# A change to a kernel

A Trainium2 kernel in raw Bass. Each change is traced through the code before it is run; then its result is given, and at the end why.

## The inputs

From the reference program:

~~~python
D_MODEL = 1024
BATCH = 1
SEQ = 256
DEPTH = 2
CHUNK = 64
Q_BLOCK = 128
D_FF = 2816
C_CONV = 512
CONV_WIDTH = 31
N_HEADS = 8
NOPE_DIM = 64
ROPE_DIM = 32
QK_DIM = NOPE_DIM + ROPE_DIM
V_DIM = 64
Q_LORA = 256
KV_LORA = 256
ROPE_THETA = 10000.0
EPS = 1e-6
D_IN = 2 * C_CONV + Q_LORA + KV_LORA + ROPE_DIM + 2 * D_MODEL
kernel_name = 'hybrid_conformer_mla_gated'
_drawn_inputs = setup_inputs
def setup_inputs(seed: int = 0) -> dict:
    key = jax.random.key(seed)
    ks = jax.random.split(key, 32)
    def nrm(k, shape, fan_in):
        return jax.random.normal(k, shape, jnp.float32) * fan_in ** -0.5
    def gain(k, shape):
        return 1.0 + 0.05 * jax.random.normal(k, shape, jnp.float32)
    def small(k, shape, s):
        return s * jax.random.normal(k, shape, jnp.float32)
    x = jax.random.normal(ks[0], (BATCH, SEQ, D_MODEL), jnp.float32)
    offset = jax.random.randint(ks[1], (BATCH, 1), 0, 1024, dtype=jnp.int32)
    positions = offset + jnp.arange(SEQ, dtype=jnp.int32)[None, :]
    return {
        'x': x,
        'positions': positions,
        'ffn1_norm': gain(ks[2], (DEPTH, D_MODEL)),
        'ffn1_w_gate': nrm(ks[3], (DEPTH, D_MODEL, D_FF), D_MODEL),
        'ffn1_w_up': nrm(ks[4], (DEPTH, D_MODEL, D_FF), D_MODEL),
        'ffn1_w_down': nrm(ks[5], (DEPTH, D_FF, D_MODEL), D_FF),
        'mix_norm': gain(ks[6], (DEPTH, D_MODEL)),
        'w_in': nrm(ks[7], (DEPTH, D_MODEL, D_IN), D_MODEL),
        'gate_bias': small(ks[8], (DEPTH, 2, D_MODEL), 0.1),
        'conv_w': nrm(ks[9], (DEPTH, CONV_WIDTH, C_CONV), CONV_WIDTH),
        'conv_b': small(ks[10], (DEPTH, C_CONV), 0.02),
        'conv_ln_g': gain(ks[11], (DEPTH, C_CONV)),
        'conv_ln_b': small(ks[12], (DEPTH, C_CONV), 0.02),
        'w_conv_out': nrm(ks[13], (DEPTH, C_CONV, D_MODEL), C_CONV),
        'cq_norm': gain(ks[14], (DEPTH, Q_LORA)),
        'ckv_norm': gain(ks[15], (DEPTH, KV_LORA)),
        'w_uq': nrm(ks[16], (DEPTH, Q_LORA, N_HEADS * QK_DIM), Q_LORA),
        'w_ukv': nrm(ks[17], (DEPTH, KV_LORA, N_HEADS * (NOPE_DIM + V_DIM)), KV_LORA),
        'q_norm': gain(ks[18], (DEPTH, QK_DIM)),
        'k_norm': gain(ks[19], (DEPTH, QK_DIM)),
        'w_mla_out': nrm(ks[20], (DEPTH, N_HEADS * V_DIM, D_MODEL), N_HEADS * V_DIM),
        'w_out': nrm(ks[21], (DEPTH, D_MODEL, D_MODEL), D_MODEL),
        'ffn2_norm': gain(ks[22], (DEPTH, D_MODEL)),
        'ffn2_w_gate': nrm(ks[23], (DEPTH, D_MODEL, D_FF), D_MODEL),
        'ffn2_w_up': nrm(ks[24], (DEPTH, D_MODEL, D_FF), D_MODEL),
        'ffn2_w_down': nrm(ks[25], (DEPTH, D_FF, D_MODEL), D_FF),
    }
def setup_inputs(seed=0):
    import zlib
    import numpy as np
    out = dict(_drawn_inputs(seed))
    spreads = {}
    factors = {'gate_bias': 3.198,
     'conv_b': 2.993,
     'conv_ln_b': 6.404,
     'cq_norm': 8.0,
     'ckv_norm': 7.192,
     'q_norm': 8.0,
     'k_norm': 8.0}
    for name, (base, spread) in spreads.items():
        noise = np.random.default_rng([zlib.crc32(name.encode()), seed]).standard_normal(out[name].shape)
        drawn = base * np.exp(spread * noise) if base else spread * noise
        out[name] = __import__('jax').numpy.asarray(drawn.astype(out[name].dtype))
    for name, factor in factors.items():
        out[name] = (out[name] * factor).astype(out[name].dtype)
    return out
~~~

## The kernel

This version passes the check below. Parts that the changes do not touch are left out, as marked.

~~~python
from contextlib import ExitStack
import numpy as np
import concourse.bass as bass
from concourse import mybir
ALU = mybir.AluOpType
ACT = mybir.ActivationFunctionType
AX = mybir.AxisListType
F32 = mybir.dt.float32
F32R = mybir.dt.float32r
BF16 = mybir.dt.bfloat16
I32 = mybir.dt.int32
P = 128
DEPTH = 2
D = 1024
SEQ = 256
TT = SEQ // P
# ... lines 17 to 20 left out
C = 512
CT = C // P
W = 31
H = 8
NOPE, ROPE, VD = 64, 32, 64
QK = NOPE + ROPE
# ... lines 27 to 32 left out
EPS = 1e-6
SCALE = float(QK) ** -0.5
MASKED = -1e30
UNIT = 4 * PR
RAW = 3
RING = 6
LEAD = 5
U_FFN = 3 * NCH
U_MIX = 24
U_LAYER = 2 * U_FFN + U_MIX
# ... lines 43 to 53 stand in the diff
V_W = 0
V_CB = CT * W
V_LG = V_CB + CT
V_LB = V_LG + CT
# ... lines 58 to 60 left out
V_N = V_QK + 2
# ... lines 62 to 75 left out
def trunk(nc, a):
    with ExitStack() as ctx:
        def sb(name, shape, dt=F32):
            return ctx.enter_context(nc.sbuf_tensor(name, shape, dt))
        def sem(name):
            return ctx.enter_context(nc.semaphore(name))
        raw = sb("raw", [P, RAW, UNIT])
        whi = sb("whi", [P, RING, UNIT], F32R)
        wlo = sb("wlo", [P, RING, UNIT], F32R)
# ... lines 85 to 92 left out
        ktok = sb("ktok", [P, TT, H, QK])
        vtok = sb("vtok", [P, TT, H, VD])
        cu = sb("cu", [P, CT, W - 1 + SEQ])
        cacc = sb("cacc", [P, CT, SEQ])
        qkT = sb("qkT", [P, 2, 2 * SEQ])
        pT = sb("pT", [P, 2, 3 * P])
        bias = sb("bias", [P, C])
# ... lines 100 to 102 left out
        vec = sb("vec", [P, V_N])
# ... lines 104 to 107 left out
        small = sb("small", [P, 96 + TT * ROPE])
        expo = sb("expo", [P, 1])
        zero = sb("zero", [P, C], BF16)
        ss = small[:, 0:2]
        ms = small[:, 2:4]
        rs = small[:, 4:6]
        ss4 = small[:, 6:10]
        rs4 = small[:, 10:14]
# ... lines 116 to 124 stand in the diff
        gu = gates[:, 1, 0:TT * FC].rearrange("p (t f) -> p t f", t=TT)
        pr = gates[:, :, 2 * D - PR:2 * D]
        junk = gates[:, :, 0:H * QK]
        qtok = htok[:, 0:TT * H * QK].rearrange("p (t h d) -> p t h d", t=TT, h=H)
        otok = gain[:, :].rearrange("p (t n) -> p t n", t=TT)
# ... lines 130 to 132 left out
        prob = tail.rearrange("p (t k) -> p t k", t=TT)
        csq = cu[:, :, W - 1:W - 1 + SEQ]
        bank = ctx.enter_context(nc.psum_tensor("bank", [P, 8, 512], F32))
        raw_landed = [sem(f"raw_landed{i}") for i in range(RAW)]
        whi_ready = sem("whi_ready")
        wlo_ready = sem("wlo_ready")
# ... lines 139 to 165 left out
        pr_ready = sem("pr_ready")
        kr_ready = sem("kr_ready")
# ... lines 168 to 173 left out
        lat_lo = sem("lat_lo")
        tanh_ready = sem("tanh_ready")
        cu_ready = sem("cu_ready")
        q_done = sem("q_done")
        kv_done = sem("kv_done")
        q_ready = sem("q_ready")
# ... lines 180 to 182 left out
        qk_ms = sem("qk_ms")
        qk_rs = sem("qk_rs")
        qk_norm = sem("qk_norm")
        pool_step = sem("pool_step")
        gate_done = sem("gate_done")
        gate_sum = sem("gate_sum")
        gate_ready = sem("gate_ready")
        qkt_done = sem("qkt_done")
# ... lines 191 to 197 stand in the diff
        pt_ready = sem("pt_ready")
        pv_done = sem("pv_done")
        o_ready = sem("o_ready")
# ... lines 201 to 203 left out
        tap = sem("tap")
# ... lines 205 to 229 left out
        def unit_waits(eng, l, u):
            eng.wait_ge(wlo_ready, l * U_LAYER + u + (RAW + 1))
        def unit_released(eng, l, u):
            eng.wait_ge(unit_free, l * U_LAYER + u + (RING + 1))
# ... lines 234 to 237 left out
        def per_norm_half(l, n, t, h):
            return l * (6 * TT) + ((n * TT + t) * 2 + h + 1)
        def slot(u, n):
# ... lines 241 to 246 stand in the diff
            with eng.Fori(0, (NCH - 3) // 2) as i:
                pair(i * 2 + 1, 1)
                pair(i * 2 + 2, 2)
            last()
        @block.sync
        def _(sp):
            def place(l, u, u0, pairs):
                sp.wait_ge(wlo_ready, l * U_LAYER + u + 1)
                for dst, src in pairs:
                    sp.dma_start(dst, src).then_inc(raw_landed[slot(u0, RAW)], 16)
# ... lines 257 to 269 left out
            def load_gain(l, n):
                sp.wait_ge(h_ready, l * (3 * TT) + (n * TT + 1))
                sp.dma_start(gain[:, :], norms[n][bass.ds(l, 1), :].to_broadcast([P, D])).then_inc(gain_landed, 16)
# ... lines 273 to 293 left out
            with sp.Fori(0, DEPTH) as l:
# ... lines 295 to 297 left out
                sp.dma_start(vec[:, :], a["vec"][l]).then_inc(vec_landed, 16)
                for n, w in enumerate((a["q_norm"], a["k_norm"])):
                    sp.dma_start(qkg[:, n, :], w[bass.ds(l, 1), NOPE:QK].to_broadcast([P, ROPE])).then_inc(vec_landed, 16)
                for h in range(2):
                    block_of(l, UM + M_PR + h, a["w_in"], 4 * h * P, 4, O1, PR)
                def conv_units(base, j):
# ... lines 304 to 312 stand in the diff
                for h in range(2):
                    block_of(l, UM + M_MLA + h, a["w_mla_out"], 2 * h * P, 2, 0, D)
                for h in range(2):
                    block_of(l, UM + M_CO + h, a["w_conv_out"], 2 * h * P, 2, 0, D)
# ... lines 317 to 325 left out
        def _(pool):
# ... lines 327 to 332 left out
            def root(out, in_):
                return nc.gpsimd.tensor_tensor(out, in_, expo[:, :].to_broadcast([P, out.shape[-1]]), ALU.pow)
            def norm(l, n):
                for t in range(TT):
                    pool.wait_ge(ms_ready, per_norm(l, n, t))
                    root(rs[:, t:t + 1], ms[:, t:t + 1]).then_inc(rs_ready, 1)
            with pool.Fori(0, DEPTH) as l:
# ... lines 340 to 382 left out
                root(rs4, ss4).then_inc(pr_rs, 1)
                pool.wait_ge(vec_landed, (l + 1) * 48)
                pool.wait_ge(trig_ready, (l + 1) * 2)
                pool.wait_ge(pr_ready, (l + 1) * 2)
# ... lines 387 to 391 left out
                def seen():
# ... lines 393 to 409 left out
                for t in range(TT):
                    step(nc.gpsimd.tensor_tensor(qtok[:, t, :, NOPE:QK], qtok[:, t, :, NOPE:QK],
                                                 qkg[:, 0:1, :].to_broadcast([P, H, ROPE]), ALU.mult))
                seen()
                rotate(qtok[:, :, :, NOPE:NOPE + HALF], qtok[:, :, :, NOPE + HALF:QK],
# ... lines 415 to 424 stand in the diff
        @block.tensor
        def _(pe):
            def products(out, lhs, rhs, start, stop, skip=False):
                (lh, ll), (rh, rl) = lhs, rhs
                nc.tensor.matmul(out, lh, rh, start=start, stop=False, skip_group_check=skip)
                nc.tensor.matmul(out, lh, rl, start=False, stop=False, skip_group_check=skip)
                return nc.tensor.matmul(out, ll, rh, start=False, stop=stop, skip_group_check=skip)
# ... lines 432 to 437 left out
            def gT(k, t):
                return gThi[:, k, t * P:(t + 1) * P], gTlo[:, k, t * P:(t + 1) * P]
            def wt(u0, n, k, row, cols):
                return view(whi, u0, n, k)[:, row, cols], view(wlo, u0, n, k)[:, row, cols]
# ... lines 442 to 454 left out
            def ffn(l, f):
                n = 2 * f
                def gate_up(c, c0, t):
                    if not isinstance(c, int) or c > 0:
                        pe.wait_ge(gu_ready, per_ffn(l, f, c - 1, t))
                    for h in range(2):
                        if isinstance(c, int) and c == 0:
                            pe.wait_ge(nlo, per_norm_half(l, n, t, h))
                        if t == 0:
                            unit_waits(pe, l, unit_gu(f, c, h))
# ... lines 465 to 534 left out
            def conv_in(l, j, base, b0, between=None):
                for g in range(2):
                    u = UM + base + g
                    unit_waits(pe, l, u)
                    for ct in range(2):
                        if between and (g, ct) == (1, 0):
                            between(l)
                        for k in range(KD):
                            ins = products(bank[:, b0 + g, ct * SEQ:(ct + 1) * SEQ],
                                           wt(u, 2048, KD, k, slice(ct * P, (ct + 1) * P)), hT(k),
                                           start=(k == 0), stop=(k == KD - 1))
                    ins.then_inc(unit_free, 1)
            def head_turn(l, h):
                if h == 0:
                    pe.wait_ge(pool_step, (l + 1) * N_ROT)
                    pe.wait_ge(qk_norm, (l + 1) * 2)
                else:
                    pe.wait_ge(qkt_ready, l * (2 * H) + 2 * h)
                for j, tok in enumerate((qtok, ktok)):
                    for t in range(TT):
                        o = j * SEQ + t * P
                        ins = nc.tensor.transpose(bank[0:QK, 4, o:o + P], tok[:, t, h, :], ident[:, :])
                ins.then_inc(qkt_done, 1)
            def head_scores(l, h):
                pe.wait_ge(qkt_ready, l * (2 * H) + 2 * h + 2)
                if h:
                    pe.wait_ge(max_ready, l * (2 * H) + 2 * h)
                q = qkT[0:QK, h % 2, :]
                nc.tensor.matmul(bank[:, 5, 0:P], q[:, 0:P], q[:, SEQ:SEQ + P], start=True, stop=True)
                nc.tensor.matmul(bank[:, 5, P:3 * P], q[:, P:2 * P], q[:, SEQ:2 * SEQ], start=True,
                                 stop=True).then_inc(s_done, 1)
            def head_probs(l, h):
                pe.wait_ge(exp_ready, l * H + h + 1)
                if h:
                    pe.wait_ge(pt_ready, l * H + h)
                nc.tensor.transpose(bank[:, 6, 0:P], prob[:, 0, 0:P], ident[:, :])
                nc.tensor.transpose(bank[:, 6, P:2 * P], prob[:, 1, 0:P], ident[:, :])
                nc.tensor.transpose(bank[:, 6, 2 * P:3 * P], prob[:, 1, P:2 * P], ident[:, :]).then_inc(pt_done, 1)
            def head_values(l, h):
                pe.wait_ge(pt_ready, l * H + h + 1)
# ... lines 575 to 583 stand in the diff
                    if i in between:
                        between[i]()
                    if t == 0:
                        unit_waits(pe, l, u + i)
# ... lines 588 to 594 left out
                    elif i == units - 1:
                        ins.then_inc(done, 1)
            def mean(l):
                pe.wait_ge(tap, (l + 1) * N_TAP)
# ... lines 599 to 603 left out
            def mixer(l):
                for t in range(TT):
                    norm(l, 1, t)
                    for h in range(2):
                        u = UM + M_PR + h
                        if t == 0:
                            unit_waits(pe, l, u)
                        pe.wait_ge(nlo, per_norm_half(l, 1, t, h))
                        for k in range(4):
                            for m in range(2):
                                ins = products(bank[:, 2 * t + m, 0:PR // 2], hT(4 * h + k, t),
                                               wt(u, 4 * PR, 4, k, slice(m * PR // 2, (m + 1) * PR // 2)),
                                               start=(h == 0 and k == 0), stop=(h == 1 and k == 3))
                        if t == 1:
                            ins.then_inc(unit_free, 1)
# ... lines 619 to 635 stand in the diff
                    if t == 0:
                        unit_waits(pe, l, UM + M_UKV)
                        pe.wait_ge(lat_lo, l * 4 + 4)
# ... lines 639 to 667 stand in the diff
                                           start=(kh == 0 and k == 0), stop=(kh == 1 and k == 3))
                        if t == 1:
# ... lines 670 to 686 stand in the diff
                for t in range(TT):
                    if t == 0:
                        pe.wait_ge(o_ready, (l + 1) * H)
                    for k in range(4):
                        ins = nc.tensor.transpose(bank[:, 4 + t, k * P:(k + 1) * P], otok[:, t, k * P:(k + 1) * P],
# ... lines 692 to 725 left out
            pe.sem_inc(unit_free, RING)
# ... lines 727 to 734 left out
        def _(act):
            def split(l, u0, turns=0):
                n = (l * (U_LAYER // RAW) + turns + (u0 // RAW + 1)) * 32
                act.wait_ge(raw_landed[slot(u0, RAW)], n)
                act.wait_ge(unit_free, l * U_LAYER + turns * RAW + (u0 + 1))
                nc.scalar.activation(whi[:, slot(u0, RING), 0:USED[u0]], raw[:, slot(u0, RAW), 0:USED[u0]],
                                     ACT.Copy).then_inc(whi_ready, 1)
            def norm_squares(l, n, t):
# ... lines 743 to 745 left out
                nc.scalar.activation(htok[:, t * D:(t + 1) * D], x[:, t, :], ACT.Square,
                                     accum_out=ss[:, t:t + 1]).then_inc(sq_ready, 1)
# ... lines 748 to 802 left out
            def mixer(l):
                s = iter(range(UM + LEAD, UM + U_MIX + LEAD))
                def one():
                    split(l, next(s))
                def load_bias(g):
                    act.dma_start(bias[:, :], a["gate_bias"][l, g // 2:g // 2 + 1, (g % 2) * C:(g % 2 + 1) * C]
                                  .to_broadcast([P, C])).then_inc(bias_landed, 16)
# ... lines 810 to 813 left out
                for t in range(TT):
# ... lines 815 to 819 left out
                    nc.scalar.activation(pr[:, t, :].rearrange("p (m n) -> p m n", m=2),
                                         bank[:, 2 * t:2 * t + 2, 0:PR // 2], ACT.Copy).then_inc(pr_ready, 1)
                    act.wait_ge(pr_ready, l * 2 + t + 1)
                    for j in range(2):
                        nc.scalar.activation(junk[:, t, j * QL:(j + 1) * QL], pr[:, t, j * QL:(j + 1) * QL], ACT.Square,
                                             accum_out=ss4[:, 2 * t + j:2 * t + j + 1]).then_inc(pr_sq, 1)
                one()
                one()
                act.wait_ge(vec_landed, (l + 1) * 48)
                for j in range(2):
                    act.wait_ge(lat_tr, l * 2 + j + 1)
# ... lines 831 to 864 stand in the diff
                                             ACT.Copy).then_inc(kv_ready, 1)
                    act.wait_ge(pool_step, l * N_ROT + 7)
                    nc.scalar.activation(ktok[:, t, 1:H, NOPE:QK],
                                         ktok[:, t, 0:1, NOPE:QK].to_broadcast([P, H - 1, ROPE]),
                                         ACT.Copy).then_inc(kr_ready, 1)
# ... lines 870 to 872 left out
                for t in range(TT):
                    nc.scalar.activation(squares[:, t, :, NOPE:QK],
                                         krope[:, t:t + 1, :].to_broadcast([P, H, ROPE]), ACT.Square)
                nc.scalar.activation(squares[:, :, :, 0:NOPE], ktok[:, :, :, 0:NOPE],
# ... lines 877 to 882 stand in the diff
                        nc.scalar.activation(qkT[0:QK, h % 2, j * SEQ:(j + 1) * SEQ],
# ... lines 884 to 895 stand in the diff
                    nc.scalar.activation(pT[:, h % 2, :], bank[:, 6, 0:3 * P], ACT.Copy).then_inc(pt_ready, 1)
                def gate_tanh(g):
                    for t in range(TT):
                        act.wait_ge(gate_sum, l * 8 + (g * 2 + t + 1))
                        o = gates[:, t, g * C:(g + 1) * C]
                        nc.scalar.activation(o, o, ACT.Tanh, scale=0.5).then_inc(gate_ready, 1)
                    if g < 3:
                        load_bias(g + 1)
# ... lines 904 to 926 stand in the diff
                for t in range(TT):
                    act.wait_ge(ot_done, l * 2 + t + 1)
                    nc.scalar.activation(hThi[:, 0:4, t * P:(t + 1) * P],
                                         bank[:, 4 + t, :].rearrange("p (k n) -> p k n", k=4),
                                         ACT.Copy).then_inc(ot_hi, 1)
                gate_tanh(3)
                one()
                act.dma_start(gain[:, :], norms[2][bass.ds(l, 1), :].to_broadcast([P, D])).then_inc(gain_landed, 16)
                load_tables(ACT.Silu, 89)
                act.wait_ge(ln_ready, l + 1)
                for ct in range(CT):
                    nc.scalar.activation(cacc[:, ct, :], cacc[:, ct, :], ACT.Silu,
                                         scale=vec[:, V_LG + ct:V_LG + ct + 1],
                                         bias=vec[:, V_LB + ct:V_LB + ct + 1]).then_inc(act_silu, 1)
                act.wait_ge(act_silu, (l + 1) * CT)
                nc.scalar.activation(gThi[:, :, :], cacc[:, :, :], ACT.Copy).then_inc(c_hi, 1)
                one()
                one()
                for t in range(TT):
                    for h in range(2):
                        act.wait_ge(yt_done, l * 4 + t * 2 + h + 1)
                        nc.scalar.activation(hThi[:, 4 * h:4 * h + 4, t * P:(t + 1) * P],
                                             bank[:, 2 * t + h, :].rearrange("p (k n) -> p k n", k=4),
                                             ACT.Copy).then_inc(yt_hi, 1)
# ... lines 951 to 958 left out
            act.dma_start(x[:, 1, :], a["x"][0, P:SEQ, :]).then_inc(x_landed[1], 16)
# ... lines 960 to 974 left out
        def _(dve):
            def split(l, u0, turns=0):
                dve.wait_ge(whi_ready, l * U_LAYER + turns * RAW + (u0 + 1))
# ... lines 978 to 1000 left out
            def residual(l, stage, t, b0, u_last):
# ... lines 1002 to 1005 left out
                nc.vector.scalar_tensor_tensor(out=x[:, t, :], in0=bank[:, b0:b0 + 2, :].rearrange("p b n -> p (b n)"),
                                               scalar=0.5, in1=x[:, t, :], op0=ALU.mult,
                                               op1=ALU.add).then_inc(x_new, 1)
            def ffn(l, f):
                def mul(c, t):
# ... lines 1011 to 1013 left out
                    nc.vector.tensor_tensor(gu[:, t, :], sgate[:, t, :], bank[:, 4 + t, FC:2 * FC],
                                            ALU.mult).then_inc(gu_ready, 1)
# ... lines 1016 to 1053 left out
            def mixer(l):
                s = iter(range(UM + LEAD, UM + U_MIX + LEAD))
                done = [0]
                seen = {}
# ... lines 1058 to 1068 stand in the diff
                        if k == 0:
                            ins = nc.vector.tensor_scalar(o, i, w, None, ALU.mult)
                        else:
                            ins = nc.vector.scalar_tensor_tensor(out=o, in0=i, scalar=w, in1=o, op0=ALU.mult,
# ... lines 1073 to 1079 stand in the diff
                    for _ in range(n):
                        now = [w for ct, w in work.items() if w and ct // 2 < len(ready)][:2]
                        if now:
                            conv(*now[turn[0] % len(now)].pop(0))
                            turn[0] += 1
                ready = []
                def conv_gate(j, b0):
                    dve.wait_ge(tanh_ready, l * 2 + j + 1)
                    nc.vector.scalar_tensor_tensor(out=cu[:, 2 * j:2 * j + 2, W - 1:W - 1 + SEQ],
                                                   in0=cacc[:, 2 * j:2 * j + 2, :], scalar=1.0,
                                                   in1=bank[:, b0, :].rearrange("p (c n) -> p c n", c=2),
                                                   op0=ALU.add, op1=ALU.mult).then_inc(cu_ready, 1)
                    dve.wait_ge(cu_ready, l * 2 + j + 1)
                    ready.append(j)
                dve.wait_ge(pr_sq, (l + 1) * 4)
                nc.vector.tensor_scalar(ss4, ss4, 1.0 / QL, EPS, ALU.mult, ALU.add).then_inc(pr_ms, 1)
                dve.wait_ge(pr_rs, l + 1)
                lat = pr[:, :, 0:QL + KVL].rearrange("p t (j n) -> p t j n", j=2)
                nc.vector.tensor_tensor(lat, lat, rs4.rearrange("p (t j) -> p t j", t=2).unsqueeze(3)
                                        .to_broadcast([P, TT, 2, QL]), ALU.mult).then_inc(pr_norm, 1)
                one()
                dve.wait_ge(vec_landed, (l + 1) * 48)
                for j in range(2):
                    dve.wait_ge(lat_hi, l * 4 + 2 * j + 2)
                    for k in range(2):
                        nc.vector.scalar_tensor_tensor(out=gTlo[:, 2 * j + k, :],
                                                       in0=bank[:, 6 + j, k * SEQ:(k + 1) * SEQ],
                                                       scalar=vec[:, V_CQ + 2 * j + k:V_CQ + 2 * j + k + 1],
# ... lines 1108 to 1157 stand in the diff
                    for t in range(TT):
                        if t == 0:
                            dve.wait_ge(gate_done, l * 4 + g + 1)
                            dve.wait_ge(bias_landed, l * 64 + 16 * (g + 1))
                        else:
# ... lines 1163 to 1190 stand in the diff
                nc.vector.tensor_tensor(cacc[:, :, :], cacc[:, :, :],
                                        bank[:, 3:4, 0:SEQ].to_broadcast([P, CT, SEQ]),
                                        ALU.subtract).then_inc(xc_ready, 1)
                head_out(H - 1)
# ... lines 1195 to 1200 left out
                def gated(t, half, b0, ready_sem):
                    o = gates[:, t, half * D:(half + 1) * D]
                    nc.vector.scalar_tensor_tensor(out=o, in0=o, scalar=1.0,
                                                   in1=bank[:, b0:b0 + 2, :].rearrange("p b n -> p (b n)"),
                                                   op0=ALU.add, op1=ALU.mult).then_inc(ready_sem, 1)
                dve.wait_ge(var_done, l + 1)
                nc.vector.tensor_scalar(ms, bank[:, 6, SEQ:SEQ + TT], EPS, None, ALU.add).then_inc(lnv_ready, 1)
                dve.wait_ge(lnr_ready, l + 1)
                for t in range(TT):
                    nc.vector.tensor_scalar(diag[:, t, :], ident[:, :], rs[:, t:t + 1], float(C), ALU.mult,
                                            ALU.mult).then_inc(diag_ready, 1)
                dve.wait_ge(lnb_done, l + 1)
# ... lines 1213 to 1218 stand in the diff
                gated(0, 1, 2, ym_ready)
                dve.wait_ge(c_hi, l + 1)
                rest(gTlo[:, :, :], cacc[:, :, :], gThi[:, :, :]).then_inc(c_lo, 1)
                nc.vector.memset(small[:, 90:91], 0.0).then_inc(vec_used, 1)
# ... lines 1223 to 1226 left out
                for t in range(TT):
# ... lines 1228 to 1234 left out
                    for h in range(2):
                        o = gates[:, t, h * C:(h + 1) * C]
                        nc.vector.tensor_tensor(o, o, gates[:, t, D + h * C:D + (h + 1) * C],
                                                ALU.add).then_inc(y_ready, 1)
# ... lines 1239 to 1252 left out
            dve.sem_inc(wlo_ready, RAW)
# ... lines 1254 to 1285 left out
def kernel(**inputs):
# ... lines 1287 to 1291 left out
    taps = np.asarray(inputs["conv_w"]).reshape(DEPTH, W, CT, P).transpose(0, 3, 2, 1).reshape(DEPTH, P, CT * W)
# ... lines 1293 to 1305 left out
~~~

## The check

Each version is built for the chip and then run in the instruction-level simulator with its race detector on. The run must end, and the outputs must be finite and agree with the reference within bounds. A version can fail by a data race, a semaphore race, a deadlock, NaN or inf, wrong values, a read of memory that it has not written, or a refusal by the build. The simulator fills memory that was never written with NaN and refuses most reads of bytes that still belong to an earlier tile.

## Change 1, to the kernel above

~~~diff
--- before.py
+++ after.py
@@ -43,11 +43,12 @@
 UB = (0, U_FFN + U_MIX)
 UM = U_FFN
 assert U_LAYER % RING == 0 and U_LAYER % RAW == 0
-M_PR, M_C01, M_C23, M_UQ, M_UKV, M_G, M_MLA, M_CO, M_WO = 0, 2, 4, 6, 7, 8, 16, 18, 20
+M_PR, M_C01, M_UQ, M_UKV, M_C23, M_G, M_MLA, M_CO, M_WO = 0, 2, 4, 5, 6, 8, 16, 18, 20
 USED = [2048] * U_LAYER
 USED[UM + M_PR] = USED[UM + M_PR + 1] = 4 * PR
 USED[UM + M_UQ] = 2 * H * QK
-EARLY_TAPS = (14, 8, 8)
+EARLY_TAPS = (10, 8)
+POOL_FIRST, POOL_LAST = UM + 11, UM + 20
 N_TAP = CT * (W + 1)
 N_ROPE = 36
 N_ROT = 15
@@ -116,9 +117,8 @@
         ssqk = small[:, 14:46]
         rsqk = small[:, 46:78]
         krope = small[:, 96:96 + TT * ROPE].rearrange("p (t d) -> p t d", t=TT)
-        qscale = ssqk[:, 0:16]
-        mx = small[:, 78:80]
-        nmx = small[:, 80:82]
+        neg_qscale = ssqk[:, 0:16]
+        neg_max = small[:, 80:82]
         psum_h = small[:, 82:84]
         rsum = (small[:, 84:86], small[:, 86:88])
         sgate = gates[:, 0, 0:TT * FC].rearrange("p (t f) -> p t f", t=TT)
@@ -191,7 +191,6 @@
         qkt_ready = sem("qkt_ready")
         s_done = sem("s_done")
         max_ready = sem("max_ready")
-        nmx_ready = sem("nmx_ready")
         exp_ready = sem("exp_ready")
         rsum_ready = sem("rsum_ready")
         pt_done = sem("pt_done")
@@ -241,6 +240,10 @@
             return u % n
         def view(t, u0, n, k):
             return t[:, slot(u0, RING), 0:n].rearrange("p (k n) -> p k n", k=k)
+        def q_pieces(t):
+            if t == 0:
+                return (bank[:, 0, :], 0, 512), (bank[:, 1, 0:256], 512, H * QK)
+            return (bank[:, 1, 256:512], 0, 256), (bank[:, 2, :], 256, H * QK)
         block = ctx.enter_context(nc.Block())
         def chunks(eng, f, first, pair, last):
             first()
@@ -304,9 +307,9 @@
                     for g in range(2):
                         block_of(l, UM + base + g, a["w_in"], 0, KD, g * C + j * 256, 256)
                 conv_units(M_C01, 0)
-                conv_units(M_C23, 1)
                 block_of(l, UM + M_UQ, a["w_uq"], 0, 2, 0, H * QK)
                 block_of(l, UM + M_UKV, a["w_ukv"], 0, 2, 0, H * (NOPE + VD))
+                conv_units(M_C23, 1)
                 for g in range(4):
                     for h in range(2):
                         block_of(l, UM + M_G + 2 * g + h, a["w_in"], 4 * h * P, 4, O4 + g * C, C)
@@ -415,10 +418,16 @@
                        *(cossin[:, i].unsqueeze(2).to_broadcast([P, TT, H, HALF]) for i in range(2)),
                        rot[:, 0], rot[:, 1])
                 assert steps == N_ROT
-                pool.wait_ge(qk_ms, l * 2 + 1)
-                root(rsqk[:, 0:16], ssqk[:, 0:16]).then_inc(qk_rs, 1)
                 pool.wait_ge(qk_ms, l * 2 + 2)
                 root(rsqk[:, 16:32], ssqk[:, 16:32]).then_inc(qk_rs, 1)
+                root(rsqk[:, 0:16], ssqk[:, 0:16]).then_inc(qk_rs, 1)
+                unit_waits(pool, l, POOL_FIRST - 1)
+                for u in range(POOL_FIRST, POOL_LAST + 1):
+                    n = USED[u]
+                    pool.wait_ge(whi_ready, l * U_LAYER + u + 1)
+                    nc.gpsimd.tensor_tensor(wlo[:, slot(u, RING), 0:n], raw[:, slot(u, RAW), 0:n],
+                                            whi[:, slot(u, RING), 0:n].bitcast(F32),
+                                            ALU.subtract).then_inc(wlo_ready, 1)
                 pool.wait_ge(lnv_ready, l + 1)
                 root(rs, ms).then_inc(lnr_ready, 1)
                 norm(l, 2)
@@ -575,9 +584,10 @@
                 if h:
                     pe.wait_ge(o_ready, l * H + h)
                 p = pT[:, h % 2, :]
-                nc.tensor.matmul(bank[:, 7, 0:VD], p[:, 0:P], vtok[:, 0, h, :], start=True, stop=True)
-                nc.tensor.matmul(bank[:, 7, VD:2 * VD], p[:, P:2 * P], vtok[:, 0, h, :], start=True, stop=False)
-                nc.tensor.matmul(bank[:, 7, VD:2 * VD], p[:, 2 * P:3 * P], vtok[:, 1, h, :], start=False,
+                o = bank[:, 5, 3 * P:3 * P + 2 * VD]
+                nc.tensor.matmul(o[:, 0:VD], p[:, 0:P], vtok[:, 0, h, :], start=True, stop=True)
+                nc.tensor.matmul(o[:, VD:2 * VD], p[:, P:2 * P], vtok[:, 0, h, :], start=True, stop=False)
+                nc.tensor.matmul(o[:, VD:2 * VD], p[:, 2 * P:3 * P], vtok[:, 1, h, :], start=False,
                                  stop=True).then_inc(pv_done, 1)
             def rows_out(l, u, units, lhs, t, b0, done, between={}):
                 for i in range(units):
@@ -619,17 +629,14 @@
                         elif h == 1:
                             ins.then_inc(pr_done, 1)
                 conv_in(l, 0, M_C01, 4, between=latents_turn)
-                pe.wait_ge(pr_ready, (l + 1) * 2)
-                conv_in(l, 1, M_C23, 0)
                 for t in range(TT):
                     if t == 0:
                         unit_waits(pe, l, UM + M_UQ)
                         pe.wait_ge(lat_lo, l * 4 + 2)
-                        pe.wait_ge(cu_ready, l * 2 + 2)
+                        pe.wait_ge(pr_ready, (l + 1) * 2)
                     for k in range(2):
-                        for m in range(2):
-                            ins = products(bank[:, 2 * t + m, 0:4 * QK], gT(k, t),
-                                           wt(UM + M_UQ, 2 * H * QK, 2, k, slice(m * 4 * QK, (m + 1) * 4 * QK)),
+                        for b, c0, c1 in q_pieces(t):
+                            ins = products(b, gT(k, t), wt(UM + M_UQ, 2 * H * QK, 2, k, slice(c0, c1)),
                                            start=(k == 0), stop=(k == 1))
                     ins.then_inc(unit_free if t else q_done, 1)
                 for t in range(TT):
@@ -639,29 +646,29 @@
                         pe.wait_ge(cu_ready, l * 2 + 1)
                     for k in range(2):
                         for m in range(2):
-                            ins = products(bank[:, 4 + 2 * t + m, :], gT(2 + k, t),
+                            ins = products(bank[:, 3 + 2 * t + m, :], gT(2 + k, t),
                                            wt(UM + M_UKV, 2048, 2, k, slice(m * 512, (m + 1) * 512)),
                                            start=(k == 0), stop=(k == 1))
                     ins.then_inc(unit_free if t else kv_done, 1)
+                pe.wait_ge(q_ready, (l + 1) * 4)
+                conv_in(l, 1, M_C23, 0)
                 for u8 in range(8):
                     g, kh = u8 // 2, u8 % 2
                     b0 = 2 if g % 2 == 0 else 0
                     u = UM + M_G + u8
                     if u8 == 0:
                         pe.wait_ge(kv_ready, l * 8 + 8)
-                    if u8 > 1:
-                        head_turn(l, u8 - 1)
+                    else:
+                        head_turn(l, u8)
                     for t in range(TT):
-                        if u8 == 1 and t == 1:
+                        if u8 == 0 and t == 1:
                             head_turn(l, 0)
                         if t == 0:
                             unit_waits(pe, l, u)
                         if kh == 0:
-                            if g == 0:
-                                pe.wait_ge(q_ready, l * 4 + 4)
-                            elif g == 1:
-                                pe.wait_ge(q_ready, l * 4 + 2)
-                            else:
+                            if g == 1:
+                                pe.wait_ge(cu_ready, l * 2 + 2)
+                            elif g > 1:
                                 pe.wait_ge(gate_sum, l * 8 + ((g - 2) * 2 + t + 1))
                         for k in range(4):
                             ins = products(bank[:, b0 + t, :], hT(4 * kh + k, t), wt(u, 2048, 4, k, slice(0, 512)),
@@ -670,17 +677,14 @@
                             ins.then_inc(unit_free, 1)
                         elif kh == 1:
                             ins.then_inc(gate_done, 1)
-                        if t == 0 and u8 > 1:
-                            head_probs(l, u8 - 2)
-                        if (t == 0 and u8 > 1) or (t == 1 and u8 == 1):
-                            head_scores(l, u8 - 1)
-                        if t == 0 and u8 == 7:
-                            head_turn(l, H - 1)
-                    if u8 >= 2:
-                        head_values(l, u8 - 2)
-                head_scores(l, H - 1)
-                head_probs(l, H - 2)
-                head_values(l, H - 2)
+                        if t == 0 and u8:
+                            head_probs(l, u8 - 1)
+                            head_scores(l, u8)
+                        if t == 1:
+                            if u8:
+                                head_values(l, u8 - 1)
+                            else:
+                                head_scores(l, 0)
                 head_probs(l, H - 1)
                 mean(l)
                 head_values(l, H - 1)
@@ -831,34 +835,29 @@
                     for k in range(2):
                         nc.scalar.activation(gThi[:, 2 * j + k, :], bank[:, 6 + j, k * SEQ:(k + 1) * SEQ], ACT.Copy,
                                              scale=vec[:, V_CQ + 2 * j + k:V_CQ + 2 * j + k + 1]).then_inc(lat_hi, 1)
+                one()
                 unit_released(act, l, UM + M_C01 + 1)
                 nc.scalar.activation(cacc[:, 0:2, :].rearrange("p c n -> p (c n)"), bank[:, 5, :], ACT.Tanh,
                                      scale=0.5).then_inc(tanh_ready, 1)
                 one()
-                one()
-                unit_released(act, l, UM + M_C23 + 1)
-                nc.scalar.activation(cacc[:, 2:4, :].rearrange("p c n -> p (c n)"), bank[:, 1, :], ACT.Tanh,
-                                     scale=0.5).then_inc(tanh_ready, 1)
-                one()
                 for t in range(TT):
                     if t == 0:
                         act.wait_ge(q_done, l + 1)
                     else:
                         unit_released(act, l, UM + M_UQ)
-                    for m in range(2):
-                        nc.scalar.activation(qtok[:, t, 4 * m:4 * m + 4, :].rearrange("p h d -> p (h d)"),
-                                             bank[:, 2 * t + m, 0:4 * QK], ACT.Copy).then_inc(q_ready, 1)
+                    for b, c0, c1 in q_pieces(t):
+                        nc.scalar.activation(qtok[:, t, :, :].rearrange("p h d -> p (h d)")[:, c0:c1], b,
+                                             ACT.Copy).then_inc(q_ready, 1)
                 act.wait_ge(q_ready, (l + 1) * 4)
                 nc.scalar.activation(junk, qtok.rearrange("p t h d -> p t (h d)"),
                                      ACT.Square).then_inc(qk_sq, 1)
-                one()
                 for t in range(TT):
                     if t == 0:
                         act.wait_ge(kv_done, l + 1)
                     else:
                         unit_released(act, l, UM + M_UKV)
                     for m in range(2):
-                        kv = bank[:, 4 + 2 * t + m, :].rearrange("p (h d) -> p h d", h=4)
+                        kv = bank[:, 3 + 2 * t + m, :].rearrange("p (h d) -> p h d", h=4)
                         nc.scalar.activation(ktok[:, t, 4 * m:4 * m + 4, 0:NOPE], kv[:, :, 0:NOPE],
                                              ACT.Copy).then_inc(kv_ready, 1)
                         nc.scalar.activation(vtok[:, t, 4 * m:4 * m + 4, :], kv[:, :, NOPE:NOPE + VD],
@@ -877,6 +876,11 @@
                                      ACT.Square).then_inc(qk_sq, 1)
                 one()
                 one()
+                unit_released(act, l, UM + M_C23 + 1)
+                nc.scalar.activation(cacc[:, 2:4, :].rearrange("p c n -> p (c n)"), bank[:, 1, :], ACT.Tanh,
+                                     scale=0.5).then_inc(tanh_ready, 1)
+                one()
+                one()
                 def head_copy(h):
                     act.wait_ge(qkt_done, l * H + h + 1)
                     for j in range(2):
@@ -884,12 +888,10 @@
                                              bank[0:QK, 4, j * SEQ:(j + 1) * SEQ], ACT.Copy,
                                              scale=vec[0:QK, V_QK + j:V_QK + j + 1]).then_inc(qkt_ready, 1)
                 def head_exp(h):
-                    act.wait_ge(nmx_ready, l * H + h + 1)
-                    nc.scalar.activation(prob[:, 0, 0:P], prob[:, 0, 0:P], ACT.Exp, bias=nmx[:, 0:1],
-                                         scale=qscale[:, h:h + 1],
+                    act.wait_ge(max_ready, l * (2 * H) + 2 * h + 2)
+                    nc.scalar.activation(prob[:, 0, 0:P], prob[:, 0, 0:P], ACT.Exp, bias=neg_max[:, 0:1], scale=-1.0,
                                          accum_out=psum_h[:, 0:1])
-                    nc.scalar.activation(prob[:, 1, :], prob[:, 1, :], ACT.Exp, bias=nmx[:, 1:2],
-                                         scale=qscale[:, H + h:H + h + 1],
+                    nc.scalar.activation(prob[:, 1, :], prob[:, 1, :], ACT.Exp, bias=neg_max[:, 1:2], scale=-1.0,
                                          accum_out=psum_h[:, 1:2]).then_inc(exp_ready, 1)
                 def head_probs(h):
                     act.wait_ge(pt_done, l * H + h + 1)
@@ -904,23 +906,17 @@
                 def load_tables(function, column):
                     nc.scalar.activation(small[:, column:column + 1], expo[:, :], function)
                 load_tables(ACT.Exp, 88)
-                for u8 in range(8):
-                    if u8 >= 1 and u8 != 2:
-                        head_copy(u8 - 1)
+                one()
+                head_copy(0)
+                for u8 in range(1, 8):
                     if u8 == 1:
                         head_exp(0)
-                        head_copy(1)
+                    head_copy(u8)
                     one()
-                    if u8 >= 2:
-                        head_probs(u8 - 2)
-                    if u8 % 2 == 0 and u8:
+                    head_probs(u8 - 1)
+                    if u8 % 2 == 0:
                         gate_tanh(u8 // 2 - 1)
-                    if u8 == 7:
-                        head_copy(H - 1)
-                    if u8 > 1:
-                        head_exp(u8 - 1)
-                head_probs(H - 2)
-                head_exp(H - 1)
+                    head_exp(u8)
                 head_probs(H - 1)
                 act.wait_ge(xc_ready, l + 1)
                 nc.scalar.activation(csq, cacc[:, :, :], ACT.Square).then_inc(csq_ready, 1)
@@ -1058,11 +1054,13 @@
                 def one():
                     split(l, next(s))
                 def conv(ct, k):
-                    if ct in seen:
-                        dve.wait_ge(tap, l * N_TAP + seen[ct])
-                    o = cacc[:, ct, :]
+                    half = ct % 2
+                    if half in seen:
+                        dve.wait_ge(tap, l * N_TAP + seen[half])
+                    o = bank[:, 7, half * SEQ:(half + 1) * SEQ]
                     if k == W:
-                        ins = nc.vector.tensor_scalar(o, o, 0.5, vec[:, V_CB + ct:V_CB + ct + 1], ALU.mult, ALU.add)
+                        ins = nc.vector.tensor_scalar(cacc[:, ct, :], o, 0.5, vec[:, V_CB + ct:V_CB + ct + 1], ALU.mult,
+                                                      ALU.add)
                     else:
                         i = cu[:, ct, k:k + SEQ]
                         w = vec[:, V_W + ct * W + k:V_W + ct * W + k + 1]
@@ -1073,7 +1071,7 @@
                                                                  op1=ALU.add)
                     ins.then_inc(tap, 1)
                     done[0] += 1
-                    seen[ct] = done[0]
+                    seen[half] = done[0]
                 work = {ct: [(ct, k) for k in range(W + 1)] for ct in range(CT)}
                 turn = [0]
                 def taps(n):
@@ -1108,50 +1106,55 @@
                                                        in1=gThi[:, 2 * j + k, :].bitcast(F32), op0=ALU.mult,
                                                        op1=ALU.subtract).then_inc(lat_lo, 1)
                 one()
+                one()
                 conv_gate(0, 4)
+                dve.wait_ge(lat_lo, (l + 1) * 4)
                 one()
                 taps(EARLY_TAPS[0])
-                one()
-                conv_gate(1, 0)
-                one()
-                tok = ktok[:, :, :, :]
-                for j in range(2):
+                def sums(j):
                     dve.wait_ge(qk_sq, l * 2 + j + 1)
-                    sums = ssqk[:, 16 * j:16 * j + 16]
-                    nc.vector.tensor_reduce(sums, junk.rearrange("p t (h d) -> p t h d", h=H), AX.X,
+                    of = ssqk[:, 16 * j:16 * j + 16]
+                    nc.vector.tensor_reduce(of, junk.rearrange("p t (h d) -> p t h d", h=H), AX.X,
                                             ALU.add).then_inc(qk_sum, 1)
                     dve.wait_ge(qk_sum, l * 2 + j + 1)
-                    nc.vector.tensor_scalar(sums, sums, 1.0 / QK, EPS, ALU.mult, ALU.add).then_inc(qk_ms, 1)
-                    taps(EARLY_TAPS[1 + j])
-                    if j:
-                        dve.wait_ge(qk_rs, l * 2 + 2)
-                        nc.vector.tensor_scalar(qscale, rsqk[:, 0:16], SCALE, None, ALU.mult).then_inc(qk_norm, 1)
-                        dve.wait_ge(kr_ready, (l + 1) * 2)
-                        r = rsqk[:, 16:32].rearrange("p (t h) -> p t h", t=TT).unsqueeze(3)
-                        nc.vector.tensor_tensor(tok, tok, r.to_broadcast([P, TT, H, QK]), ALU.mult).then_inc(qk_norm, 1)
-                    one()
+                    nc.vector.tensor_scalar(of, of, 1.0 / QK, EPS, ALU.mult, ALU.add).then_inc(qk_ms, 1)
+                sums(0)
+                taps(EARLY_TAPS[1])
+                sums(1)
+                one()
+                dve.wait_ge(qk_rs, l * 2 + 1)
+                dve.wait_ge(kr_ready, (l + 1) * 2)
+                tok = ktok[:, :, :, :]
+                r = rsqk[:, 16:32].rearrange("p (t h) -> p t h", t=TT).unsqueeze(3)
+                nc.vector.tensor_tensor(tok, tok, r.to_broadcast([P, TT, H, QK]), ALU.mult).then_inc(qk_norm, 1)
+                one()
+                conv_gate(1, 0)
+                assert next(s) == POOL_FIRST
+                for u in range(POOL_FIRST + 1, POOL_LAST + 1):
+                    next(s)
+                dve.wait_ge(qk_rs, l * 2 + 2)
+                nc.vector.tensor_scalar(neg_qscale, rsqk[:, 0:16], -SCALE, None, ALU.mult).then_inc(qk_norm, 1)
                 def head_max(h):
                     dve.wait_ge(s_done, l * H + h + 1)
                     if h:
                         dve.wait_ge(pt_done, l * H + h)
+                    if h == 0:
+                        dve.wait_ge(qk_norm, (l + 1) * 2)
                     nc.vector.memset(small[:, 94:95], 0.0)
                     nc.vector.tensor_tensor_reduce(out=prob[:, 0, 0:P], in0=bank[:, 5, 0:P], in1=mask[:, P:2 * P],
-                                                   scale=1.0, scalar=-3e38, op0=ALU.add, op1=ALU.max,
-                                                   accum_out=mx[:, 0:1]).then_inc(max_ready, 1)
+                                                   scale=neg_qscale[:, h:h + 1], scalar=3e38, op0=ALU.add,
+                                                   op1=ALU.min, accum_out=neg_max[:, 0:1]).then_inc(max_ready, 1)
                     nc.vector.tensor_tensor_reduce(out=prob[:, 1, :], in0=bank[:, 5, P:3 * P], in1=mask[:, :],
-                                                   scale=1.0, scalar=-3e38, op0=ALU.add, op1=ALU.max,
-                                                   accum_out=mx[:, 1:2]).then_inc(max_ready, 1)
-                    dve.wait_ge(max_ready, l * (2 * H) + 2 * h + 2)
-                    nc.vector.scalar_tensor_tensor(out=nmx, in0=mx, scalar=-1.0,
-                                                   in1=qscale.rearrange("p (t h) -> p t h", t=TT)[:, :, h],
-                                                   op0=ALU.mult, op1=ALU.mult).then_inc(nmx_ready, 1)
+                                                   scale=neg_qscale[:, H + h:H + h + 1], scalar=3e38, op0=ALU.add,
+                                                   op1=ALU.min, accum_out=neg_max[:, 1:2]).then_inc(max_ready, 1)
                 def head_sum(h):
                     dve.wait_ge(exp_ready, l * H + h + 1)
                     nc.vector.reciprocal(rsum[h % 2], psum_h).then_inc(rsum_ready, 1)
                 def head_out(h):
                     dve.wait_ge(pv_done, l * H + h + 1)
                     dve.wait_ge(rsum_ready, l * H + h + 1)
-                    nc.vector.tensor_tensor(otok[:, :, h * VD:(h + 1) * VD], bank[:, 7, 0:2 * VD].rearrange("p (t d) -> p t d", t=TT),
+                    nc.vector.tensor_tensor(otok[:, :, h * VD:(h + 1) * VD],
+                                            bank[:, 5, 3 * P:3 * P + 2 * VD].rearrange("p (t d) -> p t d", t=TT),
                                             rsum[h % 2].unsqueeze(2).to_broadcast([P, TT, VD]),
                                             ALU.mult).then_inc(o_ready, 1)
                 def gate_bias(g):
@@ -1163,28 +1166,18 @@
                             unit_released(dve, l, UM + M_G + 2 * g + 1)
                         nc.vector.tensor_tensor(gates[:, t, g * C:(g + 1) * C], bank[:, (2 if g % 2 == 0 else 0) + t, :],
                                                 bias[:, :], ALU.add).then_inc(gate_sum, 1)
-                for u8 in range(8):
-                    if u8 == 1:
-                        head_max(0)
-                        one()
-                        one()
-                        head_max(1)
-                        one()
-                    taps(6)
-                    if u8 % 2 == 0 and u8:
+                taps(14)
+                head_max(0)
+                for u8 in range(1, 8):
+                    taps(7)
+                    if u8 > 1:
+                        head_out(u8 - 2)
+                    if u8 % 2 == 0:
                         gate_bias(u8 // 2 - 1)
-                    if u8 > 1:
-                        one()
-                    if u8 > 2:
-                        head_max(u8 - 1)
-                    if u8:
-                        taps(6)
-                    if u8 >= 2:
-                        head_out(u8 - 2)
-                    if u8 >= 1:
-                        head_sum(u8 - 1)
+                    head_sum(u8 - 1)
+                    head_max(u8)
+                    taps(7)
                 taps(CT * W)
-                head_max(H - 1)
                 head_out(H - 2)
                 head_sum(H - 1)
                 dve.wait_ge(mean_done, l + 1)
@@ -1213,6 +1206,7 @@
                 nc.vector.tensor_tensor(cacc[:, :, :], cacc[:, :, :],
                                         bank[:, 6:7, 0:SEQ].to_broadcast([P, CT, SEQ]),
                                         ALU.mult).then_inc(ln_ready, 1)
+                unit_waits(dve, l, POOL_LAST)
                 one()
                 dve.wait_ge(gate_ready, (l + 1) * 8)
                 dve.wait_ge(mla_done, l + 1)
~~~

### Trace

1. Hunks in order.
- Constants: units are UQ 4, UKV 5, C23 6-7. EARLY_TAPS is (10, 8), and Pool owns units 11 to 20 (all relative to UM).
- `small`: `neg_qscale` sits over `ssqk[:, 0:16]`, `neg_max` is 80:82, and `mx` and `nmx_ready` go.
- `q_pieces` puts q in banks 0, 1, 2.
- Sync loads the units in the new order.
- Pool: k root before q root, then ten splits incrementing `wlo_ready`.
- PE: values move to bank 5 columns 384:512, kv to banks 3-6, C23 after kv, and heads start one turn earlier.
- ACT: reordered `one()`, tanh and q copies; Exp with scale -1.
- DVE: taps accumulate in bank 7, the scaled min reduce replaces max, and head turns change.

2. Do the split counts agree? DVE starts at unit 5. Its `one()` calls are: after `pr_norm` (5), two after `lat_lo` (6, 7), after `conv_gate(0, 4)` (8), after `sums(1)` (9), after the ktok product (10). `next(s)` is then 11, as the assert asks, and the loop consumes 12 to 20. The old code consumed 5 to 20 before the same tail, so 21 follows.
ACT: two, one before tanh, one after it, two after the squares, two after the second tanh, one before `head_copy(0)`, seven in the loop. That is 16, as before.

3. Can two engines incrementing `wlo_ready` meet a wait wrongly? It starts at RAW = 3, so unit u is ready at u + 4. Pool first runs `unit_waits(pool, l, POOL_FIRST - 1)`, which needs unit 10 from DVE, the last DVE increment there. DVE resumes after `unit_waits(dve, l, POOL_LAST)`. The two series never overlap in the printed lines. Lines 1195 to 1200 are left out, but by the count in step 2 the tail starts at unit 21.

4. Pool's operands: raw, whi as F32, wlo, all SBUF, so no PSUM access. `whi_ready` at u + 1 follows ACT's `raw_landed` and `unit_free` waits, covering the raw bytes and the free wlo slot. Sync reloads a raw slot only after `wlo_ready`.

5. Early turns, looking for a cycle. ACT split 5 needs unit -1 free, 6 needs unit 0, 7 needs unit 1, 8 needs unit 2. PE frees 0 and 1 in the latent products and 2 and 3 in `conv_in(l, 0)`, whose weights were split already. DVE takes 6 and 7 before `conv_gate(0, 4)`. PE then does q (unit 4), kv (unit 5), waits for four q copies, and does C23 (6, 7). ACT splits 9 and 10 need units 3 and 4 free. Split 11 needs unit 5, 12 needs 6, and 13 needs 7 free and wlo 10. DVE supplies wlo 10 after `kr_ready` and `qk_rs` 1, which do not wait for the heads. No cycle.

6. Head turns. At u8 = 0 PE does gate t = 0, then `head_turn(l, 0)` needs `qk_norm` 2. DVE gives that after `conv_gate(1, 0)`, fed by the ACT tanh after unit 7 is released. `head_scores(0)` needs `head_copy(0)`.
At u8 = 1, ACT does exp 0, copy 1, and split 14 (unit 8 free, wlo 11 from Pool). PE does turn 1, gate, probs 0, scores 1, values 0. DVE does sum 0, max 1.
At u8 = 4, PE needs `gate_sum` 1 and 2, given by `gate_bias(0)` in DVE turn 2. `head_out(2)` needs values 2 from PE turn 3.
At u8 = 7, ACT splits unit 20, which needs unit 14 free from PE turn 6 and wlo 17. After the loop PE has only probs 7, mean, values 7, while DVE finishes taps and `head_out(6)`. It drains.

7. Bank 7 taps. `[:2]` with alternation gives ct 0 the even turns and ct 1 the odd. ct 0 ends at turn 62. Turn 63 is ct 2 on half 0, turn 64 ends ct 1, turn 65 starts ct 3 on half 1. Halves never mix, and `seen[half]` waits for the previous tap, including the `k == W` read. Before the first tap, `dve.wait_ge(lat_lo, (l + 1) * 4)` closes the latent reads of bank 7. Taps total 10 + 8 + 14 + 98 = 130, at least 128, so `tap` reaches N_TAP. Each instruction has at most one PSUM input.

8. Reuse of other banks. q over pr: `pr_ready` 2. kv over conv banks 4 and 5: `cu_ready` 1; over bank 6: `lat_lo` 4. C23 over 0 and 1: `q_ready` 4. Gate 0 on 2 and 3: q and kv copies. Gate 1 on 0 and 1: `cu_ready` 2. Byte reuse is covered.

9. Same bank, other bytes? q t = 0 signals `q_done`, and ACT reads bank 1 columns 0:256 while PE may write 256:512 for t = 1. Values in bank 5 can likewise run beside `head_max`, and `head_scores(n)` beside `head_out(n - 2)`. The PSUM page of the Trainium skill says such engine pairs on one bank and quadrant collide on silicon, even on disjoint columns. The bytes are disjoint. The question left is whether the check works by bytes or by bank; no printed line shows it.

10. Do start flags harm these neighbours? They clear bits, not data. t = 0 of q has finished accumulating. In values, the second matmul starts and the third adds with no matmul between. Scores are start-and-stop. Numbers survive.

11. Softmax values. neg_qscale is -rs*SCALE. With (scores + mask) multiplied by it, masked entries are large and positive, and the min is -max. Exp of `-out + neg_max` equals the old value. This rests on the scale acting after the add and accepting a [P, 1] operand; the Trainium skill does not say. `qk_norm` 2 precedes the read, and `qk_rs` 2 precedes overwriting `ssqk`.

12. Scratch reuse. `head_max(h)` waits `pt_done` h, so exp h-1 has read `neg_max` and prob. `head_sum(h - 1)` precedes `head_max(h)` on DVE, so `psum_h` is read before exp h. The swapped Pool roots match their waits: `qk_rs` 1 for k, 2 for q.

13. Weighing: semaphores, slots, counts and bytes close. The riskiest new access is PE writing bank 1 for q t = 1 beside ACT's t = 0 read. Only disjoint columns in `q_pieces` separate them, so a bank-level check would report B. The scale operand is the second risk. A pass is the likelier forecast, with the bank overlap as the main doubt.

Verdict before the run: it passes the check (chance of passing: 60 in 100).

### Result

The version failed with a data race.

~~~text
PsumBankConflict: PSUM bank conflict (core 0): Activation READ(bank) and the earlier PE WRITE(bank) both use PSUM bank 1, partitions 0-31, and nothing orders them: the earlier instruction is PE instruction #1120 and engine Activation is only synchronized with PE instructions through #1111.
Prior Instruction I-2033 :  PE Matmult out=[dt.float32@bank_set+768:[[4096, 128], [1, 256]]] in=[dt.float32r@whi_set+2944:[[13056, 128], [1, 256]], dt.float32r@gTlo_set+384:[[1024, 128], [1, 128]]] start_tensor_calc=False stop_tensor_calc=True tile_size=(128, 128) tile_position=(0, 0) 
Current Instruction I-3890 : ACT Activation out=[dt.float32@htok_set+512:[[2048, 128], [1, 256]]] in=[dt.float32@bank_set+512:[[4096, 128], [1, 256]], 0, 1, 0] func=ActivationFunctionType.Copy  update:S[q_ready]++1
~~~

## Trying a fix

Step 9 found this: ACT's `bank_set+512` read is the t = 0 piece of bank 1, and PE's #1120 at `bank_set+768` is t = 1's, nine products past #1111, the `q_done` increment. Step 9's bank 5 pairs share the fault, so each sharing needs a wait.

~~~diff
--- before.py
+++ after.py
@@ -569,4 +569,6 @@
                 if h:
                     pe.wait_ge(max_ready, l * (2 * H) + 2 * h)
+                if h > 1:
+                    pe.wait_ge(o_ready, l * H + h - 1)
                 q = qkT[0:QK, h % 2, :]
                 nc.tensor.matmul(bank[:, 5, 0:P], q[:, 0:P], q[:, SEQ:SEQ + P], start=True, stop=True)
@@ -584,4 +586,6 @@
                 if h:
                     pe.wait_ge(o_ready, l * H + h)
+                if h < H - 1:
+                    pe.wait_ge(max_ready, l * (2 * H) + 2 * h + 4)
                 p = pT[:, h % 2, :]
                 o = bank[:, 5, 3 * P:3 * P + 2 * VD]
@@ -847,4 +851,6 @@
                         unit_released(act, l, UM + M_UQ)
                     for b, c0, c1 in q_pieces(t):
+                        if t == 0 and c0:
+                            unit_released(act, l, UM + M_UQ)
                         nc.scalar.activation(qtok[:, t, :, :].rearrange("p h d -> p (h d)")[:, c0:c1], b,
                                              ACT.Copy).then_inc(q_ready, 1)
~~~

ACT now reads bank 1 only after unit UQ is released, past every q write. Scores h wait for `head_out(h - 2)`, and values h for `head_max(h + 1)`, so bank 5 has one user at a time. In turn n DVE needs only PE work issued before those waits, so no cycle appears. What remains is the unproven per-partition `scale` of the reduce and conflicts resting on left-out lines. Chance of passing: 77 in 100.

The patched version passed the check.

The run confirms the bank 1 cure; the patched version was not run on a chip, and no run tested the two bank 5 waits alone. It cures by order, giving up ACT's second t = 0 copy beside t = 1 products, and values or scores beside `head_max` or `head_out`. "only PE work issued before those waits" is false: `head_max(n)` needs `head_scores(n)`, behind the `o_ready` wait. `head_out(n - 2)` comes earlier, so no cycle.

## Why change 1 failed

The rule comes from the PSUM page of the Trainium skill and the message: two engines may not use one PSUM bank in the same 32-partition quadrant unordered, even on different columns.

Before the change, `bank[:, 2 * t + m, 0:4 * QK]` gave each t its own banks.

A chip would be harmed if the two overlap: by that page, `PSUM_COLLISION`, status 1004, and mostly wrong data in the reader.

The trace in hindsight. Step 9 left open "whether the check works by bytes or by bank; no printed line shows it". The printed check names only a data race, so that question was fairly open, but the PSUM page already made the pair a fault. Step 13 then forecast a pass, treating disjoint columns in `q_pieces` as separation, against the page the trace had cited. Step 8 tested byte reuse only.

Step 9's bank 5 pairs break the same rule, though the first run stopped before showing them. `head_values(h)` had no wait on `head_max(h + 1)`, and `head_scores(h)` had none on `head_out(h - 2)`. The patched version adds both: `max_ready` 2h + 4 for h below 7, and `o_ready` h - 1 for h > 1. At h = 7 the old `o_ready` wait is enough, since `head_out(6)` follows every `head_max`. The old `max_ready` wait in `head_scores` is now implied for h > 1, because `head_out(h - 2)` follows `head_max(h - 1)` on DVE.

To carry over. When a change packs two PSUM outputs into one bank, list every engine's reads and writes of that bank by quadrant, and require that semaphores order each pair of different engines in one quadrant, directly or through other waits, disjoint columns included.
